# A change to a kernel

A Trainium2 kernel in raw Bass. Each change is traced through the code before it is run; then its result is given, and at the end why.

## The inputs

From the reference program:

~~~python
D_MODEL = 1024
BATCH = 1
SEQ = 512
DEPTH = 2
GRID_W = 64
CTX_LEN = 256
MIX_WIDTH = D_MODEL
F_GROUPS = 4
F_CH = MIX_WIDTH // 2 // F_GROUPS
F_WIDTH = F_GROUPS * F_CH
H_DIFF = 4
DH = MIX_WIDTH // 2 // H_DIFF // 2
DV = 2 * DH
QK_WIDTH = H_DIFF * 2 * DH
ATT_WIDTH = H_DIFF * DV
F0 = 0
Q0 = F0 + F_WIDTH
K0 = Q0 + QK_WIDTH
V0 = K0 + QK_WIDTH
G0 = V0 + ATT_WIDTH
EVEN_IN = G0 + MIX_WIDTH
CONV_WIDTH = MIX_WIDTH
CONV_K = 3
ODD_IN = 4 * CONV_WIDTH
N_EVEN = (DEPTH + 1) // 2
N_ODD = DEPTH // 2
ROPE_BASE = 10000.0
Q_BLOCK = 128
EPS = 1e-6
ATTN_SCALE = DH ** -0.5
HEAD_DIM = 64
A_HEADS = 8
A_KV = 2
B_HEADS = 8
B_KV = 2
C_HEADS = 16
D_FF = 2816
WINDOW = 128
NA_KH = 8
NA_KW = 16
ROPE_THETA = 10000.0
EVEN_IN_2 = (A_HEADS + 2 * A_KV + B_HEADS + 2 * B_KV) * HEAD_DIM
EVEN_OUT = (A_HEADS + B_HEADS) * HEAD_DIM
ODD_IN_2 = 3 * C_HEADS * HEAD_DIM
ODD_OUT = C_HEADS * HEAD_DIM
NEG_INF = -1e30
_drawn_inputs = setup_inputs
def setup_inputs(seed=0):
    out = dict(first_inputs(seed))
    for name, value in second_inputs(seed + 1).items():
        if name != "x":
            out[name + "_2"] = value
    return out
def setup_inputs(seed=0):
    import zlib
    import numpy as np
    out = dict(_drawn_inputs(seed))
    spreads = {}
    factors = {'even_q_norm': 8.0,
     'even_k_norm': 8.0,
     'even_lambda_q1': 8.0,
     'even_subln': 6.927,
     'mix_norm_2': 2.692,
     'a_q_norm_2': 8.0,
     'a_k_norm_2': 8.0,
     'b_sink_2': 64.0,
     'c_rel_bias_2': 7.107}
    for name, (base, spread) in spreads.items():
        noise = np.random.default_rng([zlib.crc32(name.encode()), seed]).standard_normal(out[name].shape)
        drawn = base * np.exp(spread * noise) if base else spread * noise
        out[name] = __import__('jax').numpy.asarray(drawn.astype(out[name].dtype))
    for name, factor in factors.items():
        out[name] = (out[name] * factor).astype(out[name].dtype)
    return out
~~~

## The kernel

This version passes the check below. Parts that the changes do not touch are left out, as marked.

~~~python
import math
from contextlib import ExitStack
import concourse.bass as bass
from concourse import mybir
import numpy as np
P = 128
F32 = mybir.dt.float32
F32R = mybir.dt.float32r
ALU = mybir.AluOpType
ACT = mybir.ActivationFunctionType
AX = mybir.AxisListType
D = 1024
# ... lines 13 to 19 left out
NA_KW = 16
WINDOW = 128
KT = D // P
# ... lines 23 to 29 left out
SEGMENTS = [("ada0", 16), ("gate_in", 8), ("fourier", 4), ("k", 4), ("q", 4), ("v", 4), ("ada1", 32),
            ("even_out", 8), ("odd_in", 32), ("odd_out", 8), ("ffn0", 68), ("even2", 12),
            ("even2_out", 8), ("ffn1", 68), ("ffn2", 68), ("odd2_v", 8), ("odd2_qk", 16),
            ("odd2_out", 8), ("ffn3", 68)]
COUNT = dict(SEGMENTS)
RAW0, SPL0 = {}, {}
# ... lines 36 to 68 left out
BAND = [(j, k) for j in range(4) for k in chunks_of(j)]
def build(nc, wstream, vecs, lams, xt, ctxt, cmat, rope, dft, wmask, nmask, nbias, out):
    with ExitStack() as ctx:
# ... lines 72 to 81 left out
        mat = sb("mat", [P, 5, P])
        rt = sb("rt", [P, 4, TOK])
        tb = sb("tb", [P, 8, TOK])
        nb = sb("nb", [P, 5, TOK])
        par = sb("par", [P, 120])
        tiny = sb("tiny", [P, 72])
        still = sb("still", [P, 4])
        c_win = sb("c_win", [P, KT, 40])
        pb = ctx.enter_context(nc.psum_tensor("pb", [P, 8, 512], F32))
        ident, ones, bones, by_pairs, by_partners = (mat[:, i, :] for i in range(5))
        sq = [nb[:, 0, :], nb[:, 1, :]]
        acc, sd, rstd = nb[:, 2, :], nb[:, 3, :], nb[:, 4, :]
        HALF = TOK // 2
        def area(off, a, b):
            return ar[:, off:off + a * b].rearrange("p (a b) -> p a b", a=a)
        def flat(ap):
            return ap.rearrange("p a b -> p (a b)")
        def vcol(name, i=0):
            return vec[:, VEC[name] + i:VEC[name] + i + 1]
        HA = [area(0, KT, KEYS), area(KT * KEYS, KT, KEYS)]
        DFTN = [[area(14336 + 4096 * m + 2048 * s, 4, HALF) for s in range(2)] for m in range(2)]
        FAB = [[area(22528 + 2048 * b + 1024 * s, 4, 256) for s in range(2)] for b in range(2)]
        FU = [[area(26624 + 1024 * b + 512 * s, 1, TOK)[:, 0, :] for s in range(2)] for b in range(2)]
        DFTC = [area(28672 + 256 * s, 1, 256)[:, 0, :] for s in range(2)]
        KA = [area(14336 + 3072 * s, 4, KEYS) for s in range(2)]
        QA = [area(20480 + 2048 * s, 4, TOK) for s in range(2)]
        VA = [area(24576 + 3072 * s, 6, TOK) for s in range(2)]
        PTA = [[area(3072 * b + 1536 * s, 6, 2 * P) for s in range(2)] for b in range(2)]
        YA = [area(6144 + 4096 * s, KT, TOK) for s in range(2)]
        H = [area(4096 * s, KT, TOK) for s in range(2)]
        A_FFN = [area(8192 + JT * TOK * s, JT, TOK) for s in range(2)]
        YO = [area(8192 + 4096 * s, KT, TOK) for s in range(2)]
        E_Q = [[area(8192 + 6144 * g + 2048 * s, 4, TOK) for s in range(2)] for g in range(2)]
        E_K = [[area(8192 + 6144 * g + 4096 + 512 * s, 1, TOK)[:, 0, :] for s in range(2)] for g in range(2)]
        E_VP = [[ar[:, o:o + 8 * P].rearrange("p (s k c) -> p s k c", s=2, k=4)
                 for o in (8192 + 6144 * g + 5120, 20480 + 1024 * g)] for g in range(2)]
        E_PT = [[area(4096 * b + 2048 * s, 4, TOK) for s in range(2)] for b in range(2)]
        Y2 = [area(22528 + 4096 * s, KT, TOK) for s in range(2)]
        O_V = ar[:, 8192:17408].rearrange("p (z k q c) -> p z k q c", z=18, k=4, q=2)
        O_Y = [[ar[:, 8192 + 1024 * hp + TOK * s:8192 + 1024 * hp + TOK * (s + 1)] for hp in range(KT)] for s in range(2)]
        O_QK = [[[area(2048 * b + 1024 * w + 512 * s, 1, TOK)[:, 0, :] for s in range(2)]
                 for w in range(2)] for b in range(2)]
        O_PT = [[area((4096, 25600)[side] + 2048 * s, 4, TOK) for s in range(2)] for side in range(2)]
        O_H = [area(17408 + 4096 * s, KT, TOK) for s in range(2)]
        O_P = [tb[:, :, :].rearrange("p a b -> p (a b)")[:, 3 * P * i:3 * P * (i + 1)] for i in range(10)]
        def bias_buffer(hp):
            if hp % 2:
                return nb[:, 0:2, :].rearrange("p a b -> p (a b)")[:, 0:6 * P]
            return rt[:, 2:4, :].rearrange("p a b -> p (a b)")[:, 2 * P:8 * P]
        def pbuf(u):
            return tb[:, 3 * (u % 2):3 * (u % 2) + 3, :].rearrange("p a b -> p (a b)")
        fold = tiny[:, 56:64]
        ADA_PAIRS = (0, 0, 2, 1, 1, 1, 1, 1, 1, 1, 1, 1, 1, 1, 1, 1, 1)
        V_ORDER = (3, 4, 2, 5, 0, 1)
        SUMS_AT = (9, 13, 17, 20)
        def sum0(u):
            return tiny[:, 32 + u:33 + u]
# ... lines 139 to 144 stand in the diff
        SINK = 3 * P
        def late(v):
            return 2 if v < 14 else 3
        def pair_late(w):
            return [v for v in (w - 3, w - 2) if 0 <= v < 32 and v + late(v) == w]
        def half_side(w):
            return [s for s in (w - 6, w - 5, w - 4)
                    if 0 <= s < 32 and s + 2 + late(s) + (s > 0 and s % 4 == 0) == w]
        V_BANKS = (2, 2)
        PASSES = ((0, 0), (0, 1), (1, 0))
        HI_FIRST = ((0, 0), (1, 0), (0, 1))
        W = (w_hi, w_lo)
        OWN_HOME = {}
        def weights(part, n, t=0):
            if isinstance(t, int) and t == 0 and n in OWN_HOME:
                return ar[:, OWN_HOME[n] + GW * part:OWN_HOME[n] + GW * (part + 1)]
            return W[part][:, n % SPLIT, :]
        OWN_HOME.update({SPL0["odd2_out"] + 2 + i: 17408 + 2 * GW * i for i in range(4)})
        OUT_BANKS = (0, 1, 4, 5, 0, 1, 2, 3)
        OWN_HOME.update({SPL0["even_out"] + 2 + i: 14336 + 2 * GW * i for i in range(5)})
        OWN_HOME.update({SPL0["odd_in"] + 2 + i: 24576 + 2 * GW * i for i in range(2)})
        OWN_HOME.update({SPL0["gate_in"] + 2 + i: 22528 + 2 * GW * i for i in range(2)})
        OWN_HOME.update({SPL0["even2_out"] + 2 + i: 8192 + 2 * GW * i for i in range(2)})
        ROT_BANKS = (4, 7)
        VA_BANKS = (0, 1, 2, 4, 5, 3)
        GAINS = ("q_g", "k_g", "aq_g", "ak_g")
        def gain_of(name, partner=False):
            c = 64 + GAINS.index(name) + (4 if partner else 0)
            return tiny[:, c:c + 1]
        def axial(ap):
            return ap.rearrange("p (h c x) -> p h x c", c=2, x=32)
        def rotated(c):
            return pb[:, ROT_BANKS[calls_before(c, "rope") % 2], :]
        RING0 = COUNT["ada0"] // RAW
        ADA0 = [b.rearrange("p a b -> p (a b)") for b in (raw[:, 0:2, :], raw[:, 2:4, :], tb[:, 4:8, :], rt[:, :, :])]
        s_ada0 = [sem(f"ada0_loaded{p}") for p in range(4)]
        s_raw = [sem(f"raw_loaded{i}") for i in range(RAW)]
        s_apart = sem("first_output_group_loaded")
        APART = rt[:, 0:2, :].rearrange("p a b -> p (a b)")
        def ring_count(g):
            return 16 * (g // RAW + 1 - RING0) - (16 if g % RAW == 0 and g >= RAW0["even_out"] else 0)
        s_hi, s_half = sem("w_hi_split"), sem("w_hi_half_split")
        s_still = sem("still_zero")
        s_split, s_first = sem("w_split"), sem("w_first_half_split")
        s_group = sem("groups_multiplied")
        s_ada = sem("ada_groups_multiplied")
        s_ev = sem("banks_evacuated")
        s_ld = {n: sem("loaded_" + n) for n in ("vec", "mat", "x", "ctx", "rope", "rope2", "dft", "dftc", "x2", "wmask", "lams",
                                                 "nmask")}
        s_nb = [sem(f"loaded_bias{b}") for b in range(2)]
        s_dve = sem("dve_chain")
        s_csil = sem("c_silu")
        s_par = sem("params_ready")
        s_dft_hi, s_dft_lo = sem("dft_hi"), sem("dft_lo")
        s_fu_hi = sem("fourier_u_hi")
        s_f1, s_f2 = sem("fourier_step1"), sem("fourier_step2")
        s_fab_hi, s_fab_lo = sem("fourier_ab_hi"), sem("fourier_ab_lo")
# ... lines 202 to 220 left out
        at = {n: sem("attn_" + n) for n in ("s", "mx", "e", "r", "p0", "p", "t", "hi", "lo", "o", "ob", "osq", "oss",
                                            "oln", "ors", "y", "yhi", "ylo", "dg", "oad", "c")}
        bt = {n: sem("attn2_" + n) for n in ("s", "mx", "e", "sink", "r", "p", "t", "hi", "lo", "o", "yhi", "ylo")}
        ct = {n: sem("attn3_" + n) for n in ("s", "mx", "e", "p", "t", "hi", "lo", "o", "yhi", "y0", "ylo", "qk_hi", "bm", "r")}
        ht = {n: sem("conv_" + n) for n in ("s", "yhi", "ylo")}
        ft = {n: sem("ffn_" + n) for n in ("s", "a", "ahi", "alo")}
        NORMS = ["n0", "n0c", "n1", "n2", "n3", "n4", "n5", "n6x", "n6", "n7", "n8"]
        ns = {n: sem(f"norm_{n}") for n in ("sq", "acc", "ss", "ln", "rs", "t", "hi", "lo")}
        s_out = sem("stored")
        TILE0, tiles = {}, 0
        for name, n in [("gate_in", 8), ("fourier", 4), ("k", 4), ("q", 4), ("v", 4), ("even_out", 8),
                        ("odd_in", 32), ("odd_out", 8), ("ffn0", 52), ("even2", 12), ("even2_out", 8),
# ... lines 233 to 236 left out
        FFN_X = {"ffn0": "n2", "ffn1": "n4", "ffn2": "n5", "ffn3": "n7"}
        FFN_NEXT = {"ffn0": "n3", "ffn1": "n5", "ffn2": "n6", "ffn3": "n8"}
        FFN_NUM = {"ffn0": 0, "ffn1": 1, "ffn2": 2, "ffn3": 3}
        LATER = {"n2": ("ffn1_g", 0), "n3": ("mix_g", 0), "n4": ("ffn2_g", 0), "n5": ("ffn1_g", 8), "n6x": ("mix_g", 8), "n7": ("ffn2_g", 8)}
# ... lines 241 to 264 left out
        def _(sp):
# ... lines 266 to 278 left out
            for n, (seg, groups) in enumerate(SEGMENTS):
# ... lines 280 to 298 left out
                elif groups > RAW:
# ... lines 300 to 304 left out
        def _(pool):
            pool.memset(still[:, :], 0.0).then_inc(s_still, 1)
            pool.wait_ge(s_still, 1)
            def split(g, n, t=0, guard=True, pairs=False, after=None):
                j = n % RAW
                src, hi, lo = raw[:, j, :], weights(0, n, t), weights(1, n, t)
# ... lines 311 to 321 left out
            def split_half(g, n, half, nth):
                j, cols = n % RAW, slice(half * TOK, (half + 1) * TOK)
                hi, lo = weights(0, n)[:, cols], weights(1, n)[:, cols]
                pool.wait_ge(s_raw[j], ring_count(g))
                if n in OWN_HOME:
                    pool.wait_ge(bt["s"], 32)
                elif n >= SPLIT:
# ... lines 329 to 355 left out
            def sinks(w):
                if w >= 16 + 4:
                    pool.wait_ge(bt["e"], 2 * (w - 4) + 2)
                else:
                    pool.wait_ge(bt["t"], 2 * (w - 4) + 2)
                for side in range(2):
                    h = 4 * side + (w % 16) // 4
                    pool.tensor_tensor(tb[:, P_ROWS[w % 4][side], SINK:SINK + 1], vcol("sink", h), still[:, 1:2],
                                       ALU.add).then_inc(bt["sink"], 1)
            def bias_mask(w):
                hp, j = divmod(w, 4)
                cs = chunks_of(j)
                n, first, at_mask = P * len(cs), (cs[0] - j + 1) * P, BAND.index((j, cs[0])) * P
# ... lines 369 to 372 left out
                for side in range(2):
                    b0 = 3 * P * side + first
                    pool.tensor_tensor(O_P[2 * (w % 5) + side][:, 0:n], masks[:, at_mask:at_mask + n],
                                       bias_buffer(hp)[:, b0:b0 + n], ALU.subtract).then_inc(ct["bm"], 1)
            for seg, groups in SEGMENTS:
# ... lines 378 to 413 left out
                if seg == "even2_out":
                    split(g0, n0)
                    for w in range(32):
# ... lines 417 to 424 left out
                        pool.wait_ge(bt["r"], w + 1)
                        for side in range(2):
                            p = tb[:, P_ROWS[w % 4][side], (0 if w < 16 else SINK - n):(n if w < 16 else SINK)]
                            pool.tensor_scalar(p, p, tiny[:, 40 + 2 * (w % 4) + side:41 + 2 * (w % 4) + side], 1.0,
                                               ALU.mult, ALU.mult).then_inc(bt["p"], 1)
# ... lines 430 to 463 left out
        def _(pe):
# ... lines 465 to 469 left out
            def group(bank, n, rhs, ready=None, t=0, kn=KT, k0=0, first=True, last=True,
                      middle=None):
                arrived(n, t)
                for k in range(kn):
                    if middle and k == kn // 2:
                        middle()
                    if ready:
                        ready(k0 + k)
                    for i, (a, b) in enumerate(PASSES):
                        mm = pe.matmul(pb[:, bank, :], weights(a, n, t)[:, k * P:(k + 1) * P], rhs(b, k0 + k),
                                       start=(first and k == 0 and i == 0),
                                       stop=(last and k == kn - 1 and i == 2))
                mm.then_inc(s_group, 1)
            def side_by_side(many, tile_no, n, rhs, norm, halves=False):
                def step(i, k, q):
                    a, b = HI_FIRST[q]
                    return pe.matmul(pb[:, i, :], weights(a, n + i)[:, k * P:(k + 1) * P], rhs(b, k),
# ... lines 487 to 556 left out
            for m in range(2, 8):
                bank_free(TILE0["gate_in"] + m)
                group(m % 4, SPL0["gate_in"] + m, lambda b, k: HA[b][:, k, 0:TOK],
# ... lines 560 to 574 left out
            def fourier2(g):
# ... lines 576 to 578 left out
                elif g == 0:
# ... lines 580 to 588 left out
            for m in range(6 + 1):
                if m < 4:
                    bank_free(TILE0["fourier"] + m)
                    group(m % 4, SPL0["fourier"] + m, lambda b, k: HA[b][:, k, 0:TOK])
# ... lines 593 to 621 left out
            for m in range(4):
# ... lines 623 to 630 left out
                group(m % 4, SPL0["q"] + m, lambda b, k: HA[b][:, k, 0:TOK], middle=extras)
# ... lines 632 to 680 left out
            def turn_a(u):
                pe.wait_ge(at["p"], u + 1)
                for half in range(2):
# ... lines 684 to 687 left out
                    elif half == 0:
# ... lines 689 to 709 left out
            def even_out_part(m, k0, k1):
# ... lines 711 to 714 left out
                for k in range(k0, k1):
                    pe.wait_ge(at["ylo"], k + 1)
                    for i, (a, b) in enumerate(PASSES):
                        n = SPL0["even_out"] + m
                        mm = pe.matmul(pb[:, 4 + m % 4, :], weights(a, n)[:, k * P:(k + 1) * P], YA[b][:, k, :],
# ... lines 720 to 766 left out
            for m in range(2, 4):
                even_out_part(m, 0, 7)
            for m in range(4):
                even_out_part(m, 7, KT)
            for m in range(4, 8):
                even_out_part(m, 0, KT)
            sum_squares_late("n1", 3)
            side_by_side(3, TILE0["odd_in"], SPL0["odd_in"], lambda b, k: H[b][:, k, :], "n1")
            bank_free(TILE0["odd_in"] + 3)
            group(3, SPL0["odd_in"] + 3, lambda b, k: H[b][:, k, :])
            with pe.Fori(1, 8) as t:
                for j in range(4):
                    bank_free(TILE0["odd_in"] + j, t * 4)
                    group(j, SPL0["odd_in"] + j, lambda b, k: H[b][:, k, :], None, t * 4)
            for m in range(8):
                bank_free(TILE0["odd_out"] + m)
                group(m % 4, SPL0["odd_out"] + m, lambda b, k: YO[b][:, k, :],
                      (lambda k: pe.wait_ge(ht["ylo"], k + 1)) if m == 0 else None)
            def ffn(name):
                n0, t0, norm, i = SPL0[name], TILE0[name], FFN_X[name], FFN_NUM[name]
                for j in range(4):
                    bank_free(t0 + j)
                    group(j, n0 + j, lambda b, k: H[b][:, k, :], h_ready(norm) if j == 0 else None,
                          middle=(lambda: sum_squares(norm)) if j == 1 else None)
                with pe.Fori(1, JT // 2) as t:
                    for j in range(4):
                        bank_free(t0 + j, t * 4)
                        group(j, n0 + j, lambda b, k: H[b][:, k, :], None, t * 4)
                with pe.Fori(0, 2) as t:
                    for m in range(4):
                        bank_free(t0 + 44 + m, t * 4)
                        for c in range(3):
                            pe.wait_ge(ft["alo"], JT * i + min(8 * c + 8, JT))
                            group(m, n0 + 44 + 3 * m + c, lambda b, k: A_FFN[b][:, k, :], None, t * 12,
                                  kn=min(8, JT - 8 * c), k0=8 * c, first=(c == 0), last=(c == 2))
                if FFN_NEXT[name] == "n8":
                    sum_squares_late(FFN_NEXT[name])
            ffn("ffn0")
            def even2_tile(m):
                bank_free(TILE0["even2"] + m)
                def extras():
                    if m == 1:
                        sum_squares("n3", 5)
                    if 1 <= m <= 10:
                        qk_extra(12 + m - 1)
                group(m % 4, SPL0["even2"] + m, lambda b, k: H[b][:, k, :], h_ready("n3") if m == 0 else None,
                      middle=extras)
            for m in range(11):
                even2_tile(m)
            def turn_v(i):
                pe.wait_ge(s_ev, TILE0["even2"] + 11 + i)
                if i == 1:
                    pe.wait_ge(s_vlo, 4)
                for t in range(4):
                    mm = pe.transpose(pb[:, V_BANKS[i], t * P:(t + 1) * P], tb[:, 6 + i, t * P:(t + 1) * P], ident)
                mm.then_inc(s_vt, 1)
            def pair_b(w):
# ... lines 824 to 838 stand in the diff
                            mm.then_inc(bt["s"], 1)
            def turn_b(w):
                g, i, j = pair_b(w)
                for side in range(2):
                    n = 2 * w + side
                    pe.wait_ge(bt["p"], n + 1)
                    if n >= 3:
                        pe.wait_ge(bt["lo"], n - 2)
                    cs = 4 if g == 0 else len(chunks_of(j))
                    off = 0 if g == 0 else SINK - cs * P
                    for c in range(cs):
                        mm = pe.transpose(pb[:, T_BANKS[n % 3], c * P:(c + 1) * P],
                                          tb[:, P_ROWS[w % 4][side], off + c * P:off + (c + 1) * P], ident)
                    mm.then_inc(bt["t"], 1)
            GLOBAL = [[(k, 2 * half, 2 * half + 2) for k in range(4)] for half in range(2)]
            BANDED = [[(1, 0, 2), (0, 0, 2), (2, 1, 2)], [(2, 2, 4), (3, 2, 4), (1, 2, 3)]]
            def values_b(half, side):
                head = half // 2
                g = head // 4
                pe.wait_ge(bt["lo"], 4 * half + 2 + side + 1)
                if side == 0 and half % 2 == 0 and head >= 1:
                    pe.wait_ge(bt["ylo"], head)
                pieces = (BANDED if g else GLOBAL)[half % 2]
                for c, (k, q0, q1) in enumerate(pieces):
                    for q, (a, b) in enumerate(PASSES):
                        mm = pe.matmul(pb[:, 2, q0 * P:q1 * P], E_VP[g][a][:, side, k, :],
                                       E_PT[side][b][:, k, q0 * P:q1 * P],
                                       start=(side == 0 and c == 0 and q == 0),
                                       stop=(side == 1 and c == len(pieces) - 1 and q == 2))
                if side == 1:
                    mm.then_inc(bt["o"], 1)
            pe.wait_ge(s_ev, TILE0["even2"] + 10)
            pe.wait_ge(s_qlo, 17)
            def out_piece(m, k0, k1):
                arrived(SPL0["even2_out"] + m)
# ... lines 874 to 883 stand in the diff
                if w == 2:
                    pe.wait_ge(s_qm, 22)
                if w == 16:
                    pe.wait_ge(s_qlo, 22)
                if w < 32:
                    scores_b(w)
                if w == 0:
                    turn_v(0)
                if w == 1:
                    even2_tile(11)
                if w == 2:
                    turn_v(1)
                for v in pair_late(w):
                    turn_b(v)
                if w == 4:
# ... lines 899 to 913 stand in the diff
                pe.wait_ge(s_ev, TILE0["odd2_v"])
                if half == 1:
                    pe.wait_ge(ns["rs"], norm0("n6", "rs") + 1)
                    pe.wait_ge(s_rcol, 2)
                for i in range(4):
                    n = SPL0["odd2_v"] + 4 * half + i
                    arrived(n)
                    for kk in range(2):
                        k = 2 * i + kk
                        if half == 0:
                            pe.wait_ge(ns["lo"], norm0("n6x", "lo") + k + 1)
                            if k == 3:
                                sum_squares("n6")
                                pe.wait_ge(s_accp, 1)
                                for t in range(4):
                                    mm = pe.matmul(pb[:, 6, t:t + 1], accp[:, t * P:(t + 1) * P], ones[:, 0:1],
                                                   start=True, stop=True)
                                mm.then_inc(s_csum, 1)
                        for t in range(4):
                            for q, (a, b) in enumerate(PASSES):
                                mm = pe.matmul(pb[:, 4 * half + t, :], H[a][:, k, t * P:(t + 1) * P],
                                               W[b][:, n % SPLIT, kk * TOK:(kk + 1) * TOK],
                                               start=(k == 0 and q == 0), stop=(k == KT - 1 and q == 2))
                    mm.then_inc(s_group, 1)
            def scores_c(w):
                hp, j = divmod(w, 4)
                if w >= 1:
                    pe.wait_ge(ct["mx"], 2 * w)
                pe.wait_ge(s_ev, TILE0["odd2_qk"] + 2 * hp + 2)
                lo, hi = chunks_of(j)[0], chunks_of(j)[-1] + 1
                qq, kk = O_QK[hp % 2]
                for i, (a, b) in enumerate(PASSES):
                    for side in range(2):
                        rows = slice(64 * side, 64 * side + 64)
                        mm = pe.matmul(pb[:, C_BANKS[side], 0:(hi - lo) * P], qq[a][rows, j * P:(j + 1) * P],
                                       kk[b][rows, lo * P:hi * P], start=(i == 0), stop=(i == 2))
                        if i == 2:
                            mm.then_inc(ct["s"], 1)
            def turn_c(w):
                for side in range(2):
                    n = 2 * w + side
                    pe.wait_ge(ct["p"], n + 1)
                    if n >= 3:
                        pe.wait_ge(ct["lo"], n - 2)
                    for c in range(len(chunks_of(w % 4))):
                        mm = pe.transpose(pb[:, CT_BANKS[n % 3], c * P:(c + 1) * P],
                                          O_P[2 * (w % 5) + side][:, c * P:(c + 1) * P], ident)
                    mm.then_inc(ct["t"], 1)
            HALVES = [[(1, 0, 2), (0, 0, 2), (2, 1, 2)], [(2, 2, 4), (3, 2, 4), (1, 2, 3)]]
            def values_c(half, side):
                hp, which = divmod(half, 2)
                pe.wait_ge(ct["lo"], 4 * half + 2 + side + 1)
                if side == 0 and half >= 1:
                    pe.wait_ge(ct["ylo"], 2 * half)
                for c, (k, q0, q1) in enumerate(HALVES[which]):
                    o0 = 2 * P * side + (q0 - 2 * which) * P
                    for b in range(2):
# ... lines 971 to 988 left out
            def out_c(m, k):
                n = SPL0["odd2_out"] + m
                if k == 0:
                    if m < 2:
                        pe.wait_ge(s_ev, TILE0["odd2_qk"] + 15 + m)
                    else:
                        pe.wait_ge(ct["mx"], 64)
                    arrived(n)
                pe.wait_ge(ct["ylo"], 4 * k + 4)
                for i, (a, b) in enumerate(PASSES):
                    mm = pe.matmul(pb[:, OUT_BANKS[m], :], weights(a, n)[:, k * P:(k + 1) * P], O_Y[b][k],
# ... lines 1000 to 1009 left out
            for w in range(32 + 4):
# ... lines 1011 to 1019 left out
                for m, k in OUT_C.get(w, ()):
# ... lines 1021 to 1023 left out
            for m in range(4, 8):
                bank_free(TILE0["odd2_out"] + m)
                group(OUT_BANKS[m], SPL0["odd2_out"] + m, lambda b, k: O_Y[b][k])
            ffn("ffn3")
        @block.scalar
        def _(act):
# ... lines 1030 to 1176 left out
            for u in range(23):
# ... lines 1178 to 1198 left out
                if u < 16:
                    if u >= 2:
                        act.wait_ge(at["t"], 2 * (u - 2) + 2)
                    for m in range(2):
                        act.wait_ge(at["mx"], 2 * u + m + 1)
# ... lines 1204 to 1231 left out
                    act.activation(tile(H[0], m), xtile(m), ACT.Copy, scale=scale).then_inc(ns["hi"], 1)
            def tail(norm, tile0):
                for m in range(8):
                    next_norm(norm, m, tile0 + m + 1)
                    norm_square(norm, m, x[:, m, :])
                if norm == "n1":
                    norm_rstd(norm, 3, dst=pb[:, 4, :])
                elif norm != "n3":
                    norm_rstd(norm)
# ... lines 1241 to 1253 left out
            tail("n1", TILE0["even_out"])
# ... lines 1255 to 1261 left out
            tail("n2", TILE0["odd_out"])
            def ffn(name):
# ... lines 1264 to 1272 left out
                tail(nxt, t0 + 44)
# ... lines 1274 to 1293 left out
            wm = nb[:, 1, 0:3 * P]
            act.dma_start(wm, wmask).then_inc(s_ld["wmask"], 16)
# ... lines 1296 to 1303 left out
            for w in range(32 + 6):
                for s in half_side(w - 1):
                    if s % 4 == 3:
                        head = s // 4
                        act.wait_ge(bt["o"], 2 * head + 2)
                        act.activation(Y2[0][:, head, :], pb[:, 2, :], ACT.Copy).then_inc(bt["yhi"], 1)
                for v in pair_late(w):
                    j = v % 4
                    c0, cs = (0, 4) if v < 16 else (chunks_of(j)[0], len(chunks_of(j)))
                    if v % 2 == 0 and v >= 4:
                        act.wait_ge(bt["o"], v // 2 - 1)
                    for side in range(2):
                        n = 2 * v + side
                        act.wait_ge(bt["t"], n + 1)
                        act.activation(E_PT[side][0][:, c0:c0 + cs, j * P:(j + 1) * P],
                                       pb[:, T_BANKS[n % 3], 0:cs * P].rearrange("p (a b) -> p a b", a=cs),
                                       ACT.Copy).then_inc(bt["hi"], 1)
                if w < 32:
                    g, j = w // 16, w % 4
                    n = TOK if g == 0 else P * len(chunks_of(j))
                    act.wait_ge(bt["mx"], w + 1)
                    if w == 3:
                        act.wait_ge(s_vt, 2)
                    if g == 1:
                        act.wait_ge(bt["sink"], 2 * (w - 16) + 2)
                    elif w >= 4:
                        act.wait_ge(bt["t"], 2 * (w - 4) + 2)
                    for side in range(2):
                        p, col = tb[:, P_ROWS[w % 4][side], (0 if g == 0 else SINK - n):(n if g == 0 else SINK + 1)], \
                            2 * (w % 4) + side
                        act.activation(p, pb[:, S_BANKS[w % 2][side], 0:n] if g == 0 else p, ACT.Exp,
                                       bias=tiny[:, 8 + col:9 + col], accum_out=tiny[:, 16 + col:17 + col])\
                            .then_inc(bt["e"], 1)
                if w in (0, 2):
                    v_hi(w // 2)
            tail("n4", TILE0["even2_out"])
# ... lines 1340 to 1370 left out
            for w in range(32 + 5):
# ... lines 1372 to 1399 left out
                if w < 32:
                    hp, j = divmod(w, 4)
                    for side in range(2):
                        act.wait_ge(ct["mx"], 2 * w + side + 1)
# ... lines 1404 to 1408 left out
            tail("n7", TILE0["odd2_out"])
# ... lines 1410 to 1415 left out
        def _(dve):
# ... lines 1417 to 1466 left out
                    dve.tensor_tensor(dst_lo, t_buf, dst_hi, ALU.subtract).then_inc(ns["lo"], 1)
# ... lines 1468 to 1627 left out
            for u in range(23):
# ... lines 1629 to 1631 left out
                if u < 16:
                    for m in range(2):
# ... lines 1634 to 1636 left out
                        dve.tensor_reduce(tiny[:, 16 + 2 * (u % 2) + m:17 + 2 * (u % 2) + m],
                                          pb[:, 4 + 2 * m:6 + 2 * m, :].rearrange("p a b -> p (a b)")[:, 0:KEYS],
                                          AX.X, ALU.max, negate=True).then_inc(at["mx"], 1)
# ... lines 1640 to 1694 left out
            def tail(norm, seg, groups_per_tile, group0, tile0, scale, permute=False, bank0=0, banks=None):
                for m in range(8):
                    dve.wait_ge(s_group, group0 + groups_per_tile * (m + 1))
                    if m == 0 and seg == "even_out":
                        dve.wait_ge(s_ld["x2"], 16)
                    update(norm, m, banks[m] if banks else bank0 + m % 4, scale(m), permute)
                    if norm == "n6":
                        dve.wait_ge(ns["hi"], norm0("n6x", "hi") + m + 1)
                        dve.wait_ge(s_ev, tile0 + m + 1)
                        dve.scalar_tensor_tensor(col_order(H[1][:, m, :]), by_column(x[:, m, :]), vcol("mix_g", 8 + m),
                                                 col_order(H[0][:, m, :].bitcast(F32)), ALU.mult, ALU.subtract)\
                            .then_inc(ns["lo"], 1)
                    if norm in LATER:
                        gain, i = LATER[norm]
                        dve.wait_ge(ns["hi"], norm0(norm, "hi") + m + 1)
                        dve.wait_ge(s_ev, tile0 + m + 1)
                        dve.scalar_tensor_tensor(H[1][:, m, :], x[:, m, :], vcol(gain, i + m),
                                                 H[0][:, m, :].bitcast(F32), ALU.mult, ALU.subtract)\
                            .then_inc(ns["lo"], 1)
                    if m < KT - 1 or norm not in LAST_SQUARE:
                        norm_add(norm, m)
                if norm == "n6":
                    dve.wait_ge(ns["acc"], norm0("n6", "acc") + KT)
                    dve.tensor_copy(col_order(accp), by_column(acc)).then_inc(s_accp, 1)
# ... lines 1719 to 1733 left out
            tail("n1", "even_out", 1, SPL0["even_out"], TILE0["even_out"], lambda m: par[:, 48 + m:49 + m], bank0=4)
# ... lines 1735 to 1767 left out
            tail("n2", "odd_out", 1, SPL0["odd_out"], TILE0["odd_out"], lambda m: par[:, 72 + m:73 + m])
            def ffn(name):
                n0, t0, i = SPL0[name], TILE0[name], FFN_NUM[name]
                dve.wait_ge(ns["rs"], norm0(FFN_X[name], "rs") + 1)
                with dve.Fori(0, JT // 2) as t:
                    for j in range(2):
                        dve.wait_ge(s_group, t * 4 + (n0 + 2 * j + 1))
                        dve.tensor_tensor(tb[:, j, :], pb[:, 2 * j, :], rstd, ALU.mult).then_inc(s_ev, 1)
                        dve.wait_ge(s_group, t * 4 + (n0 + 2 * j + 2))
                        dve.tensor_tensor(tb[:, 4 + j, :], pb[:, 2 * j + 1, :], rstd, ALU.mult).then_inc(s_ev, 1)
                        dve.wait_ge(s_ev, t * 4 + (t0 + 2 * j + 2))
                        dve.wait_ge(ft["s"], t * 2 + (JT * i + j + 1))
                        dve.tensor_tensor(tb[:, 6 + j, :], tb[:, 2 + j, :], tb[:, 4 + j, :], ALU.mult)\
                            .then_inc(ft["a"], 1)
                        dve.wait_ge(ft["ahi"], t * 2 + (JT * i + j + 1))
                        dve.tensor_tensor(tile(A_FFN[1], t * 2 + j), tb[:, 6 + j, :],
                                          tile(A_FFN[0], t * 2 + j).bitcast(F32), ALU.subtract)\
                            .then_inc(ft["alo"], 1)
                tail(FFN_NEXT[name], name, 3, n0 + 44, t0 + 44, lambda m: 0.5)
            ffn("ffn0")
            dest = {m: [E_Q[0][s][:, m, :] for s in range(2)] for m in range(4)}
            dest.update({4: E_K[0], 5: E_K[1]})
            dest.update({6 + m: [E_Q[1][s][:, m, :] for s in range(2)] for m in range(4)})
            def v_copy(i):
                dve.wait_ge(s_group, SPL0["even2"] + 11 + i)
                dve.tensor_tensor(tb[:, 6 + i, :], pb[:, 2 + i, :], acc, ALU.mult).then_inc(s_ev, 1)
            c = 12
            for m in range(11):
                dve.wait_ge(s_group, SPL0["even2"] + m + 1)
                if m == 5:
                    dve.wait_ge(s_table, 2)
                if m == 10:
                    v_copy(0)
                    qk_lo_part(21, *dest[9])
                else:
                    qk_gain(c, m % 4)
                    if m > 0:
                        qk_lo_part(c - 1, *dest[m - 1])
                    qk_done(c, TILE0["even2"] + m + 1)
                    c += 1
                if m in (1, 2):
                    dve.wait_ge(ns["rs"], norm0("n3", "rs") + 1)
                    dve.tensor_tensor(rt[:, 1 + m, :], rt[:, 1 + m, :], acc, ALU.mult).then_inc(s_table, 1)
            def v_lo(i):
                dve.wait_ge(s_vhi, 6 + 2 * i + 2)
                for side in range(2):
                    cols = slice(64 * side, 64 * side + 64)
                    dve.tensor_tensor(E_VP[i][1][:, side, :, cols],
                                      pb[:, V_BANKS[i], :].rearrange("p (k c) -> p k c", k=4)[:, :, cols],
                                      E_VP[i][0][:, side, :, cols].bitcast(F32), ALU.subtract).then_inc(s_vlo, 1)
            wm = nb[:, 1, 0:3 * P]
            minus_sink = tiny[:, 48:56].rearrange("p (s i) -> p s i", s=2)
            def reciprocals(v):
                c = 2 * (v % 4)
                dve.wait_ge(bt["e"], 2 * v + 2)
                dve.reciprocal(tiny[:, 40 + c:42 + c], tiny[:, 16 + c:18 + c]).then_inc(bt["r"], 1)
            for w in range(32 + 6):
                if 1 <= w < 17 and w != 2:
                    reciprocals(w - 1)
# ... lines 1827 to 1833 stand in the diff
                    else:
                        cs = chunks_of(j)
                        n, first = P * len(cs), (cs[0] - j + 1) * P
                        if w == 16:
                            dve.wait_ge(s_ld["wmask"], 16)
                        dve.wait_ge(bt["t"], 2 * (w - 4) + 2)
# ... lines 1840 to 1846 stand in the diff
                                                 ALU.mult, ALU.min).then_inc(bt["mx"], 1)
                if 17 <= w < 33:
                    reciprocals(w - 1)
                if w == 1:
                    v_lo(0)
                    reciprocals(1)
                    v_copy(1)
                if w == 3:
                    v_lo(1)
                for s in half_side(w - 1):
                    if s % 4 == 3:
                        head = s // 4
                        dve.wait_ge(bt["yhi"], head + 1)
                        dve.tensor_tensor(Y2[1][:, head, :], pb[:, 2, :], Y2[0][:, head, :].bitcast(F32),
                                          ALU.subtract).then_inc(bt["ylo"], 1)
                for v in pair_late(w):
                    j = v % 4
                    c0, cs = (0, 4) if v < 16 else (chunks_of(j)[0], len(chunks_of(j)))
                    for side in range(2):
                        n = 2 * v + side
                        dst = [E_PT[side][part][:, c0:c0 + cs, j * P:(j + 1) * P] for part in range(2)]
# ... lines 1868 to 1874 stand in the diff
                for t in range(4):
                    dve.wait_ge(s_vhi, 10 + 4 * half + t + 1)
                    dst = [O_V[:, 8 * half + 2:8 * half + 10, t, s, :] for s in range(2)]
                    dve.scalar_tensor_tensor(dst[1], pb[:, 4 * half + t, :].rearrange("p (z c) -> p z c", z=8),
                                             rcol[:, t:t + 1], dst[0].bitcast(F32), ALU.mult, ALU.subtract)\
                        .then_inc(s_ev, 1)
            norm_tiles("n6", lambda k: vcol("mix_g", 8 + k), permute=True)
            v_rows_lo(1)
            def qk_lo(m):
                i, w = divmod(m, 2)
                dve.wait_ge(ct["qk_hi"], m + 1)
                dve.scalar_tensor_tensor(O_QK[i % 2][w][1], pb[:, m % 2, :], -SCALE if w == 0 else 1.0,
                                         O_QK[i % 2][w][0].bitcast(F32), ALU.mult, ALU.subtract)\
                    .then_inc(s_ev, 1)
            qk_lo(0)
            qk_lo(1)
            for w in range(32 + 5):
                if w % 2 == 1 and (w + 3) // 2 < 16:
                    qk_lo((w + 3) // 2)
                if w < 32:
                    j, c = w % 4, 2 * (w % 4)
                    n = P * len(chunks_of(j))
                    dve.wait_ge(ct["s"], 2 * w + 2)
                    dve.wait_ge(ct["bm"], 2 * w + 2)
                    for side in range(2):
                        p = O_P[2 * (w % 5) + side][:, 0:n]
                        dve.tensor_tensor_reduce(p, pb[:, C_BANKS[side], 0:n], p, 1.0, 3.0e38, ALU.add, ALU.min,
                                                 tiny[:, 8 + c + side:9 + c + side]).then_inc(ct["mx"], 1)
                if 2 <= w < 34:
                    v = w - 2
                    j = v % 4
                    c0, cs = chunks_of(j)[0], len(chunks_of(j))
                    for side in range(2):
                        dst = [O_PT[side][part][:, c0:c0 + cs, j * P:(j + 1) * P] for part in range(2)]
                        n = 2 * v + side
                        dve.wait_ge(ct["hi"], n + 1)
                        dve.tensor_tensor(dst[1], pb[:, CT_BANKS[n % 3], 0:cs * P].rearrange("p (a b) -> p a b", a=cs),
                                          dst[0].bitcast(F32), ALU.subtract).then_inc(ct["lo"], 1)
                result = w >= 5 and w % 2 == 1
                if result:
                    half = (w - 5) // 2
                    hp, which = divmod(half, 2)
                    dve.wait_ge(ct["yhi"], 2 * half + 2)
                    cols = slice(2 * P * which, 2 * P * (which + 1))
                    for side in range(2):
                        rows = slice(64 * side, 64 * side + 64)
                        dve.tensor_tensor(nb[rows, 2, 0:2 * P], pb[0:64, 7, 2 * P * side:2 * P * (side + 1)],
                                          O_Y[0][hp][rows, cols].bitcast(F32), ALU.subtract).then_inc(ct["y0"], 1)
                if w < 32:
                    c = 2 * (w % 4)
                    dve.wait_ge(ct["e"], 2 * w + 2)
                    dve.reciprocal(tiny[:, 40 + c:42 + c], tiny[:, 16 + c:18 + c]).then_inc(ct["r"], 1)
                if result:
                    for side in range(2):
                        rows = slice(64 * side, 64 * side + 64)
                        dve.wait_ge(ct["y0"], 2 * half + side + 1)
                        dve.tensor_tensor(O_Y[1][hp][rows, cols], pb[64:128, 7, 2 * P * side:2 * P * (side + 1)],
                                          nb[rows, 2, 0:2 * P], ALU.add).then_inc(ct["ylo"], 1)
            tail("n7", "odd2_out", 1, SPL0["odd2_out"], TILE0["odd2_out"], lambda m: 1.0, permute=True,
                 banks=OUT_BANKS)
# ... lines 1935 to 1975 left out
def kernel(**inputs):
# ... lines 1977 to 2010 left out
    parts["even2_out"] = feature(a["even_w_out_2"][0][np.concatenate([paired, 512 + paired])])
# ... lines 2012 to 2035 left out
    for cc in range(NA_KW):
        for r in range(ROWS):
            first = 32 + (NA_KW - 1) - NA_KW - cc
            nb_[:, cc, r] = rel[:, ROWS - 1 - r:2 * ROWS - 1 - r, first:first + 3 * NA_KW].transpose(0, 2, 1)
# ... lines 2040 to 2053 left out
~~~

## The check

Each version is built for the chip and then run in the instruction-level simulator with its race detector on. The run must end, and the outputs must be finite and agree with the reference within bounds. A version can fail by a data race, a semaphore race, a deadlock, NaN or inf, wrong values, a read of memory that it has not written, or a refusal by the build. The simulator fills memory that was never written with NaN and refuses most reads of bytes that still belong to an earlier tile.

## Change 1, to the kernel above

~~~diff
--- before.py
+++ after.py
@@ -139,6 +139,9 @@
         C_WIN = tb[:, 3, 0:KT * 38].rearrange("p (k c) -> p k c", k=KT)
         S_BANKS = ((0, 1), (4, 5))
         T_BANKS = (3, 6, 7)
+        def score_banks(w):
+            return S_BANKS[w % 2 if w < 16 else 0]
+        EVEN2_OUT_BANKS = (4, 5, 0, 1, 4, 5, 0, 1)
         C_BANKS = (4, 5)
         CT_BANKS = (2, 3, 6)
         P_ROWS = ((5, 3), (0, 1), (2, 4), (6, 7))
@@ -824,15 +827,15 @@
                 return w // 16, (w % 16) // 4, w % 4
             def scores_b(w):
                 g, i, j = pair_b(w)
-                if 2 <= w < 18:
+                if 2 <= w < 17:
                     pe.wait_ge(bt["e"], 2 * (w - 2) + 2)
-                elif w >= 18:
-                    pe.wait_ge(bt["mx"], w - 1)
+                elif w >= 17:
+                    pe.wait_ge(bt["mx"], w)
                 lo, hi = (0, 4) if g == 0 else (chunks_of(j)[0], chunks_of(j)[-1] + 1)
                 for q, (a, b) in enumerate(PASSES):
                     for side in range(2):
                         rows = slice(64 * side, 64 * side + 64)
-                        mm = pe.matmul(pb[:, S_BANKS[w % 2][side], 0:(hi - lo) * P],
+                        mm = pe.matmul(pb[:, score_banks(w)[side], 0:(hi - lo) * P],
                                        E_Q[g][a][rows, i, j * P:(j + 1) * P], E_K[g][b][rows, lo * P:hi * P],
                                        start=(q == 0), stop=(q == 2))
                         if q == 2:
@@ -874,10 +877,12 @@
                 for k in range(k0, k1):
                     pe.wait_ge(bt["ylo"], k + 1)
                     for i, (a, b) in enumerate(PASSES):
-                        mm = pe.matmul(pb[:, m, :], weights(a, SPL0["even2_out"] + m)[:, k * P:(k + 1) * P],
+                        mm = pe.matmul(pb[:, EVEN2_OUT_BANKS[m], :], weights(a, SPL0["even2_out"] + m)[:, k * P:(k + 1) * P],
                                        Y2[b][:, k, :], start=(k == 0 and i == 0), stop=(k == KT - 1 and i == 2))
                 if k1 == KT:
                     mm.then_inc(s_group, 1)
+            OUT_B = {18: ((0, 0),), 21: ((0, 1), (0, 2)), 25: ((0, 3), (1, 0)), 29: ((1, 1), (1, 2)), 32: ((1, 3),),
+                     33: ((0, 4), (1, 4)), 34: ((0, 5), (1, 5)), 35: ((2, 0), (2, 1))}
             for w in range(32 + 5):
                 if w == 1:
                     pe.wait_ge(s_qm, 21)
@@ -899,15 +904,21 @@
                     pe.wait_ge(s_vlo, 6)
                 for s in half_side(w):
                     values_b(s // 2, s % 2)
-                if w == 34:
-                    pe.wait_ge(bt["mx"], 31)
-                    out_piece(0, 0, 6)
-            out_piece(1, 0, 3)
-            out_piece(0, 6, KT)
-            out_piece(1, 3, KT)
-            for m in range(2, 8):
+                if w == 18:
+                    pe.wait_ge(bt["e"], 32)
+                if w == 35:
+                    pe.wait_ge(bt["mx"], 32)
+                for m, k in OUT_B.get(w, ()):
+                    out_piece(m, k, k + 1)
+            for m in range(2):
+                out_piece(m, 6, 7)
+            out_piece(2, 2, 7)
+            out_piece(3, 0, 7)
+            for m in range(4):
+                out_piece(m, 7, KT)
+            for m in range(4, 8):
                 bank_free(TILE0["even2_out"] + m)
-                group(m % 4, SPL0["even2_out"] + m, lambda b, k: Y2[b][:, k, :])
+                group(EVEN2_OUT_BANKS[m], SPL0["even2_out"] + m, lambda b, k: Y2[b][:, k, :])
             ffn("ffn1")
             ffn("ffn2")
             for half in range(2):
@@ -1827,7 +1838,7 @@
                 if w < 32:
                     g, i, j, c = w // 16, (w % 16) // 4, w % 4, 2 * (w % 4)
                     dve.wait_ge(bt["s"], 2 * w + 2)
-                    s0, s1 = S_BANKS[w % 2]
+                    s0, s1 = score_banks(w)
                     if g == 0:
                         dve.tensor_reduce(tiny[:, 8 + c:10 + c], pb[:, s0:s1 + 1, :], AX.X, ALU.max, negate=True)\
                             .then_inc(bt["mx"], 1)
@@ -1840,7 +1851,7 @@
                         b = 32 + 2 * (w % 2)
                         for side in range(2):
                             link(dve.tensor_tensor_reduce(tb[:, P_ROWS[w % 4][side], SINK - n:SINK],
-                                                          pb[:, S_BANKS[w % 2][side], 0:n], wm[:, first:first + n],
+                                                          pb[:, score_banks(w)[side], 0:n], wm[:, first:first + n],
                                                           1.0, -3.0e38, ALU.add, ALU.max,
                                                           tiny[:, b + side:b + side + 1]))
                         dve.scalar_tensor_tensor(tiny[:, 8 + c:10 + c], tiny[:, b:b + 2], -1.0, minus_sink[:, :, i],
@@ -1868,7 +1879,7 @@
                         dve.wait_ge(bt["hi"], n + 1)
                         dve.tensor_tensor(dst[1], pb[:, T_BANKS[n % 3], 0:cs * P].rearrange("p (a b) -> p a b", a=cs),
                                           dst[0].bitcast(F32), ALU.subtract).then_inc(bt["lo"], 1)
-            tail("n4", "even2_out", 1, SPL0["even2_out"], TILE0["even2_out"], lambda m: 1.0)
+            tail("n4", "even2_out", 1, SPL0["even2_out"], TILE0["even2_out"], lambda m: 1.0, banks=EVEN2_OUT_BANKS)
             ffn("ffn1")
             ffn("ffn2")
             def v_rows_lo(half):
~~~

### Trace

1. Hunks in order.
 - Helpers: `score_banks(w)` gives (0,1)/(4,5) alternately for w<16 and (0,1) from w=16. `EVEN2_OUT_BANKS = (4, 5, 0, 1, 4, 5, 0, 1)`.
 - `scores_b`: waits on `bt["e"]` through w=16, then on `bt["mx"] >= w`. The output bank comes from `score_banks`.
 - `out_piece`: bank `EVEN2_OUT_BANKS[m]`. The table `OUT_B` is new.
 - PE loop: pieces inside it, with waits e>=32 at w=18 and mx>=32 at w=35. Remainders follow, then groups 4..7 in the new banks.
 - DVE: both score readers use `score_banks`.
 - `tail("n4", ...)`: `banks=EVEN2_OUT_BANKS`.

2. Are score banks reused only after their readers?
 - w=16 writes 0,1, last used by w=14. It waits e >= 2*14+2 = 30, which is w=14's second exp. ACT waited on mx there, so the DVE max is covered too.
 - w=17 writes 0,1, last used by w=16. It waits mx >= 17, and w=16 posts the 17th increment.
 - w=31 waits mx >= 31, which is w=30.
 - For g==1 ACT reads `p` in tb and not PSUM, so mx is the last PSUM read. The `link`ed reduces precede the instruction that raises mx. Reader and writer agree on every bank.

3. Can the tighter mx wait deadlock?
 - PE at w=20 needs mx(19). DVE iteration 19 needs t >= 2*15+2, which is turn_b(15), issued at PE w=18.
 - DVE must first finish iteration 18. Its pair_late is v=15, from the same turn; its reciprocals(17) needs e(17), which needs `sink`. `sinks(17)` waits for turn_b(13), issued at PE w=15.
 - At w=17, mx(16) needs t >= 26, which is turn_b(12), issued at w=14. At w=31, mx(30) needs turn_b(26), issued at w=29.
 - No printed wait points forward.

4. Are banks 4 and 5 free at w=18?
 - Their last score is w=15, and its exps bring e to 32. `pe.wait_ge(bt["e"], 32)` precedes piece (0,0).
 - T_BANKS is 3,6,7 and values use 2, so no other printed user touches 4 or 5 in this loop.
 - Bank 0 for m=2 starts at w=35 and bank 1 for m=3 after the loop, both behind mx >= 32, the last DVE score read.

5. Do the pieces cover every k once, and do the ylo waits come in time?
 - m=0: k 0 at 18; 1,2 at 21; 3 at 25; 4 at 33; 5 at 34; then 6, 7.
 - m=1: 0 at 25; 1,2 at 29; 3 at 32; 4 at 33; 5 at 34; then 6, 7.
 - m=2: 0,1 at 35; then 2..6, 7.
 - m=3: 0..6, then 7. All are complete.
 - (0,0) needs head 0, whose s=3 is issued at w=7.
 - (0,3) at 25 needs head 3. Its s=15 is issued at 15+2+3 = 20, and DVE posts ylo in iteration 21.
 - (0,5) at 34 needs s=23, issued at 28. Head 7 needs s=31, issued at 36, the last trip, before the k=7 pieces.
 - Each m has its own bank, so each `start` clears only its own bits; the Trainium skill's PSUM page gives the clearing as the whole 2 KiB bank per written quadrant. The s_group increments come in order 0,1,2,3.

6. Are the weights there?
 - m=0's split stands before Pool's loop.
 - Weights of m=2,3 have homes from 8192 to 12288, which is E_Q[0]; Pool waits s >= 32 before overwriting it.
 - Where Pool splits m=1 is in lines 417-424, left out. A split placed after Pool's trip 25 could block piece (1,0) at w=25. Nothing printed decides that.

7. Groups 4..7: with a rotation of four tiles, does `bank_free` match?
 - m=4 takes bank 4 (m=0's), m=5 bank 5 (m=1's), m=6 bank 0 (m=2's), m=7 bank 1 (m=3's). Each is the tile four earlier, so order holds inside the segment.
 - The body of `bank_free` is left out. Every printed use with `m % 4` or `j` fits "tile minus four evacuated".

8. The segment after it: `ffn("ffn1")` runs `for j in range(4): bank_free(t0 + j); group(j, ...)` in banks 0,1,2,3.
 - For j=0, the tile four earlier is even2_out m=4, which used to be in bank 0 and is now in bank 4.
 - Bank 0 now last holds m=6. DVE evacuates it in `tail` at m=6 through `banks[6] = 0`.
 - So `bank_free(t0)` passes once m=4 is evacuated, while m=6 may still be unread.

9. Does another wait cover j=0?
 - It has `h_ready("n4")`, called as `ready(k0 + k)` for each k. The body is left out; its per-k call matches a wait of `ns["lo"]` to k+1.
 - For n4, lo of tile 0 is written in `tail` at m=0, straight after tile 0's update and long before m=6.
 - The k=0 matmul, with `start=True`, writes all of bank 0 then. Only k=6 needs lo of tile 6, which follows the m=6 read. Thus k=0..5 have no order against that read.
 - PE's earlier waits reach s_ev for m=3 in group 7 and m=4 here. `arrived` concerns weights, whose slots follow s_group rather than s_ev.
 - The read of m=6 waits only for PE's group 6. Group 7 separates it in issue order on PE, but DVE is another engine and nothing makes PE wait for it.

10. Do the other ffn1 banks share this?
 - j=1 writes bank 1, last used by m=7. It follows all of group 0, whose k=7 needs lo of tile 7, so it is ordered.
 - Banks 2 and 3 had value and transpose readers that precede ylo >= 8.
 - odd2_out's `OUT_BANKS` ends 0,1,2,3, in step with ffn3's j=0..3. The new table ends 4,5,0,1 and is out of step for j=0.

11. Weighing.
 - The missing order is PE's first ffn1 matmul into bank 0 against DVE's evacuation of even2_out tile 6 from bank 0. The Trainium skill's PSUM page also names a TensorE write with a VectorE read on one bank and quadrant as a collision.
 - Typical timing may let DVE read first, so the values could survive, but a detector that looks for an ordering edge finds none.
 - Remaining doubt lies in the unseen `bank_free` and `h_ready`. The deadlock through Pool's unseen split placement ranks lower.
 - The forecast is a data race at the start of ffn1.

Verdict before the run: it fails with a data race (chance of passing: 14 in 100).

### Result

The version failed with a data race.

~~~text
PsumBankConflict: PSUM bank conflict (core 0): PE WRITE(pb) and the earlier DVE READ(pb) both use PSUM bank 0, partitions 0-31, and nothing orders them: the earlier instruction is DVE instruction #772 and engine PE is only synchronized with DVE instructions through #766.
Prior Instruction I-13323 : DVE TensorScalarPtr wait:S[groups_multiplied]>=159 out=[dt.float32@x_set+3072:[[4096, 128], [1, 512]]] in=[dt.float32@pb_set:[[4096, 128], [1, 512]], 1, dt.float32@x_set+3072:[[4096, 128], [1, 512]]] op0=AluOpType.mult reverse0=False op1=AluOpType.add reverse1=False apply_transpose=False is_tensor_scalar_addr=False is_scalar_tensor_tensor=True is_tensor_tensor_scan=False negate_second_output=False  update:S[banks_evacuated]++1
Current Instruction I-6540 :  PE Matmult wait:S[norm_lo]>=41 out=[dt.float32@pb_set:[[4096, 128], [1, 512]]] in=[dt.float32r@ar_set:[[30720, 128], [1, 512]], dt.float32r@w_hi_set:[[2048, 128], [1, 128]]] start_tensor_calc=True stop_tensor_calc=False tile_size=(128, 128) tile_position=(0, 0) 
~~~

## Trying a fix

Steps 8 and 9 found this: `x_set+3072` and `groups_multiplied>=159` mark DVE #772 as tile 6, and PE's `norm_lo>=41` is n4's tile 0. Moving tiles 6 and 7 to banks 2 and 3 makes each `bank_free` in ffn1 cover its bank's last reader.

~~~diff
--- before.py
+++ after.py
@@ -142,5 +142,5 @@
         def score_banks(w):
             return S_BANKS[w % 2 if w < 16 else 0]
-        EVEN2_OUT_BANKS = (4, 5, 0, 1, 4, 5, 0, 1)
+        EVEN2_OUT_BANKS = (4, 5, 0, 1, 4, 5, 2, 3)
         C_BANKS = (4, 5)
         CT_BANKS = (2, 3, 6)
~~~

Banks 0 and 1 then end with tiles 2 and 3, which are evacuated before tiles 4 and 5. Banks 2 and 3 end with tiles 6 and 7, in step with j=2 and j=3. Their attention readers precede `ylo >= 8`, which the k=7 pieces await. The run already reached ffn1, so an earlier deadlock is unlikely. What remains is a later fault in left-out lines. Chance of passing: 90 in 100.

The patched version passed the check.

The run confirms that moving tiles 6 and 7 to banks 2 and 3 cures the fault; the patched version was not run on a chip. No wait was added, and the rest of the change stands, its early pieces included. What the try says of `bank_free` and of tile 0 rests on left-out lines. Another cure by the printed code, which was not run: `pe.wait_ge(s_ev, TILE0["even2_out"] + 7)` before `ffn("ffn1")`.

## Why change 1 failed

A TensorE write and a VectorE read of the same bank and quadrant must be ordered; here the write comes later and must follow the read. The rule comes from the check's message and the Trainium skill's PSUM page: if the two overlap, a chip raises `PSUM_COLLISION` and the read mostly returns wrong data. Before the change, `group(m % 4, ...)` left m=4 last in bank 0, likely the very tile that `bank_free(t0)` awaits.

The trace in hindsight. Steps 8 and 9 decided it and hold. Their readings of `bank_free` and `h_ready`, and the remark on what `arrived` follows, rested on left-out bodies; the missing edge in the message agrees with all three. Step 6's doubt about Pool's split of m=1 is settled: the patched version keeps that code and ran to the end in the simulator, so no deadlock lies there.

To carry over. When a PSUM bank rotation is changed, compare its last four banks with the first banks of the next segment: a wait that counts "four tiles back" by itself protects a bank only if that tile, or an earlier-evacuated one, was its last user.
